# A change to a kernel

A Trainium2 kernel in raw Bass. Each change is traced through the code before it is run; then its result is given, and at the end why.

## The inputs

From the reference program:

~~~python
D_MODEL = 2048
BATCH = 1
SEQ = 256
DEPTH = 2
A_WIDTH = D_MODEL // 2
B_WIDTH = D_MODEL - A_WIDTH
A_GROUPS = 8
A_GROUP_DIM = A_WIDTH // A_GROUPS
CHUNK = 128
CONV_WIDTH = 3
ATTN_HEAD_DIM = 128
ATTN_HEADS = D_MODEL // ATTN_HEAD_DIM
DILATED_BRANCHES = ((128, 1), (512, 4), (2048, 16))
ATTN_BLOCK = 128
ROPE_THETA = 10000.0
FFN_DIM = 4 * D_MODEL
N_EVEN = (DEPTH + 1) // 2
N_ODD = DEPTH // 2
RMS_EPS = 1e-6
LN_EPS = 1e-5
ROPE_DIM = 64
Q_BLOCK = 128
NORM_EPS = 1e-6
NEG_INF = -1e30
DA_HEADS = 4
DA_QK_DIM = 64
DA_V_DIM = 128
DA_WIDTH = DA_HEADS * DA_V_DIM
DA_SUBLN_EPS = 1e-5
SW_HEADS = 16
SW_KV_HEADS = 2
SW_HEAD_DIM = 64
SW_WINDOW = 128
SW_WIDTH = SW_HEADS * SW_HEAD_DIM
SW_KV_WIDTH = SW_KV_HEADS * SW_HEAD_DIM
MLA_HEADS = 4
MLA_NOPE_DIM = 128
MLA_ROPE_DIM = 64
MLA_V_DIM = 128
MLA_Q_RANK = 512
MLA_KV_RANK = 512
MLA_WIDTH = MLA_HEADS * MLA_V_DIM
D_MIX = DA_WIDTH + SW_WIDTH + MLA_WIDTH
D_IN = 5952
_drawn_inputs = setup_inputs
def setup_inputs(seed=0):
    out = dict(first_inputs(seed))
    for name, value in second_inputs(seed + 1).items():
        if name != "x":
            out[name + "_2"] = value
    return out
def setup_inputs(seed=0):
    import zlib
    import numpy as np
    out = dict(_drawn_inputs(seed))
    spreads = {}
    factors = {'pre_norm_w_2': 3.189,
     'post_norm_w_2': 4.845,
     'diff_lambda_q1_2': 3.382,
     'diff_lambda_k1_2': 3.653,
     'diff_lambda_q2_2': 8.0,
     'diff_lambda_k2_2': 4.761,
     'diff_subln_w_2': 8.0,
     'sink_logits_2': 7.836,
     'mla_q_norm_w_2': 8.0,
     'mla_kv_norm_w_2': 8.0}
    for name, (base, spread) in spreads.items():
        noise = np.random.default_rng([zlib.crc32(name.encode()), seed]).standard_normal(out[name].shape)
        drawn = base * np.exp(spread * noise) if base else spread * noise
        out[name] = jnp.asarray(drawn.astype(out[name].dtype))
    for name, factor in factors.items():
        out[name] = (out[name] * factor).astype(out[name].dtype)
    return out
~~~

## The kernel

This version passes the check below. Parts that the changes do not touch are left out, as marked.

~~~python
import math
import numpy as np
import concourse.bass as bass
from concourse import mybir
from contextlib import ExitStack
F32 = mybir.dt.float32
F32R = mybir.dt.float32r
I32 = mybir.dt.int32
ACT = mybir.ActivationFunctionType
ALU = mybir.AluOpType
AXIS_X = mybir.AxisListType.X
P = 128
TOKENS = 256
TB = TOKENS // P
D = 2048
KB = D // P
UNITS = 16
LAYERS = 2
A_BLOCKS = 8
WIDE = 4 * P
KT_WIDE = UNITS // 4
INPUT_PIECES = [(0, 2), (2, 4), (4, 8), (8, 12), (12, 16)]
FIRST_PIECES = [(0, 1), (1, 2), (2, 4)]
HEADS = 16
FFN_QUARTERS = 4
DA_HEADS, SW_BLOCKS, MLA_HEADS = 4, 8, 4
# ... lines 27 to 33 left out
N_LATENT = 8
N_MLA = 2 * MLA_HEADS
N_LAYER2 = N_DA + N_KV + N_SW + N_LATENT + N_MLA + N_OUT
# ... lines 37 to 42 left out
C_LAYER2 = C_MLP1 + N_MLP
# ... lines 44 to 49 left out
FINAL_GROUPS = GROUPS * TB
# ... lines 51 to 58 left out
LATENT = 4
# ... lines 60 to 73 left out
def build(nc, stream, x_t, x_rows, columns, gains_post, lambdas, w_spatial, b_spatial, positions, tables, out):
    ctx = ExitStack()
    with ctx:
        def sb(name, shape, dt=F32):
            return ctx.enter_context(nc.sbuf_tensor(name, shape, dt))
        sems = {}
        def sem(name):
            if name not in sems:
                sems[name] = ctx.enter_context(nc.semaphore(name))
            return sems[name]
        with nc.sbuf_tensor("raw", [P, 4, UNITS * P], F32) as raw:
            pass
        w_low = sb("w_low", [P, 4, UNITS * P], F32R)
        w_high = sb("w_high", [P, 4, UNITS * P], F32R)
        with nc.sbuf_tensor("input_blocks", [P, 3 * KB // 4, 2, TOKENS], F32), nc.sbuf_tensor("gain", [P, D], F32) as gain:
            pass
        xs = sb("xs", [P, KB, 2, TOKENS], F32R)
        with nc.sbuf_tensor("x_squares", [P, KB, TOKENS], F32) as x_squares, \
                nc.sbuf_tensor("x_in", [P, KB, TOKENS], F32) as x_in:
# ... lines 93 to 95 left out
        with nc.sbuf_tensor("branch", [P, TB, D], F32) as branch:
            pass
        with nc.sbuf_tensor("latent", [P, 2 * LATENT, 2, TOKENS], F32R) as latent:
            pass
        with nc.sbuf_tensor("a_v", [P, TB, A_BLOCKS * P], F32) as a_v, \
                nc.sbuf_tensor("spatial", [P, A_BLOCKS, P], F32) as spatial, \
                nc.sbuf_tensor("bias_s", [P, A_BLOCKS, P], F32) as bias_s:
# ... lines 103 to 109 left out
        mask_causal = consts[:, 2 * P + COLS:2 * P + 2 * COLS]
        mask_window = consts[:, 2 * P + 2 * COLS:2 * P + 3 * COLS]
        rope1 = consts[:, 2 * P + 3 * COLS:].rearrange("p (a t) -> p a t", a=2)
        rope_q = rope1
        rope2 = sb("rope2", [P, 2, TOKENS])
        rope_s = sb("rope_s", [P, 2, TOKENS])
        y = sb("y", [P, 2, TOKENS])
        scaled = sb("scaled", [P, 2, TOKENS])
# ... lines 118 to 123 left out
        scale_lat = sb("scale_lat", [P, 2, TOKENS])
        swapped = sb("swapped", [P, TOKENS])
        turned = sb("turned", [P, TOKENS])
        q_t = sb("q_t", [P, TOKENS])
        k_t = sb("k_t", [P, TOKENS])
        v_t = sb("v_t", [P, TOKENS])
        v_four = sb("v_four", [P, TB, WIDE])
# ... lines 131 to 138 stand in the diff
        normed = source[:, 1, :]
# ... lines 140 to 147 left out
        def neg_max(bank, t=None):
            return small[:, 2 * bank:2 * bank + 2] if t is None else small[:, 2 * bank + t:2 * bank + t + 1]
        def denom(bank, t=None):
            return small[:, 4 + 2 * bank:6 + 2 * bank] if t is None else small[:, 4 + 2 * bank + t:5 + 2 * bank + t]
        def inverse(bank, t=None):
# ... lines 153 to 165 left out
        acc = [psum_bank(f"acc{i}") for i in range(4)]
# ... lines 167 to 172 left out
        high_ready, low_ready = sem("high_ready"), sem("low_ready")
        product_done, summed = sem("product_done"), sem("summed")
# ... lines 175 to 224 left out
        def _(pe):
# ... lines 226 to 282 left out
            def wide_unit(w, s, x, kt, a, part, n, bank, start, stop):
                return nc.tensor.matmul(acc[bank][:, :], x[:, kt, part, rows(n)], w[:, s, a * WIDE:(a + 1) * WIDE],
                                        start=start, stop=stop, skip_group_check=True)
# ... lines 286 to 338 left out
                def ready(kt, part):
                    if part == 0:
                        pe.wait_ge(sem("inner_ready"), split0 + max(kt + 1, KB - KT_WIDE))
# ... lines 342 to 367 left out
                    def ready(kt, part):
                        k = turned_at(half, kt // KT_WIDE)
                        pe.wait_ge(sem("xs_ready" if part else "xs_high"), inputs_at(n, k) - KT_WIDE + kt % KT_WIDE + 1)
# ... lines 371 to 391 left out
            def spread(r):
                pe.wait_ge(sem("root_ready"), r + 1)
                for n in range(TB):
                    mm = nc.tensor.matmul(extra[:, n * P:(n + 1) * P], root_of[:, n:n + 1].to_broadcast([P, P]), ident,
                                          start=True, stop=True, skip_group_check=True)
                mm.then_inc(sem("spread_done"), 1)
            def scores(u, bank, pairs, q_ready):
# ... lines 399 to 404 left out
                mm.then_inc(sem("scores_done"), 1)
            def turn_prob(u, bank, count=1):
                pe.wait_ge(sem("prob_ready"), u + count)
                for lo, to in ((0, 0), (P, P), (2 * P, 2 * P)):
                    mm = nc.tensor.transpose(score[bank][:, to:to + P], prob[:, bank, lo:lo + P], ident)
                mm.then_inc(sem("prob_turned"), count)
            def turn_value(v, o):
                pe.wait_ge(sem("v_scaled"), v + 1)
                pe.wait_ge(sem("out_read"), at(o))
                for n in range(TB):
# ... lines 415 to 424 stand in the diff
                a, b = part
# ... lines 426 to 501 left out
                def ready():
                    pe.wait_ge(sem("rotated"), 2 * hd + 2)
# ... lines 504 to 526 left out
                        pe.wait_ge(sem("v_four_ready"), TB * i + TB)
# ... lines 528 to 536 left out
            out_section(C_OUT1, 2, 80, ((2, 3), (0, 1)), C_OUT1 - 2, 5 * FINAL_GROUPS, hooks={
                0: {2: lambda: dilated_weigh(hd - 1), 6: lambda: dilated_scores(hd)},
# ... lines 539 to 546 stand in the diff
                    for j in range(2):
                        a = j * (P // 2)
                        scores(u0 + 2 * hd + j, j, [(q_t[a:a + P // 2, :], k_t[a:a + P // 2, :])], ready)
                def diff_stat(hd):
                    pe.wait_ge(sem("head_squared"), DA_HEADS * l + hd + 1)
                    pe.wait_ge(sem("scale_ready"), 5 + 7 * l + hd)
                    sum_over_features(head_sq, "stat_done")
# ... lines 554 to 569 stand in the diff
                        if j == 0 and hd > 1:
# ... lines 571 to 586 left out
                diff_weigh(hd)
# ... lines 588 to 594 stand in the diff
                def window_weigh(b):
# ... lines 596 to 598 left out
                def window(i, first):
                    for g in range(2):
# ... lines 601 to 607 left out
                        def ready():
                            pe.wait_ge(sem("rotated"), rot0 + 11 + b)
# ... lines 610 to 615 left out
                def latent_stat(k):
# ... lines 617 to 623 left out
                for i in range(N_LATENT):
                    hooks = {1: {14: lambda: window_turns(SW_BLOCKS - 1)}, LATENT + 2: {4: lambda: spread(r0 + 5)}}
                    product(c + i, i % 4, xs, hooks=hooks.get(i))
                    if i == 1:
# ... lines 628 to 683 stand in the diff
                act.wait_ge(landed[s], (c - s) * 4 + 16)
                nc.scalar.activation(w_high[:, s, 0:units * P], raw[:, s, 0:units * P], ACT.Copy)\
                    .then_inc(high_ready, 1)
            def ahead(c, s, units=UNITS):
                high(c + AHEAD, (s + AHEAD) % 4, units)
# ... lines 689 to 692 left out
            def passage(m, c, last_sum, gain_read):
                def turn(k):
# ... lines 695 to 750 left out
            def split_high(src, b, s):
                act.wait_ge(sem("source_ready"), src + 1)
                nc.scalar.activation(inner[:, b, 0], source[:, s, :], ACT.Copy).then_inc(sem("inner_high"), 1)
# ... lines 754 to 793 left out
                act.wait_ge(sem("rot_sin"), at(rot) if free is None else free)
                exchange(y[:, s % 2, :], half, to)
            def exchange(src, half, to=swapped):
                for a in range(0, P, half):
                    b = a + half if (a // half) % 2 == 0 else a - half
                    cp = nc.scalar.activation(to[a:a + half, :], src[b:b + half, :], ACT.Copy)
                cp.then_inc(sem("swapped_ready"), 1)
# ... lines 801 to 808 left out
            def copy_prob(u, bank, count=1):
                act.wait_ge(sem("prob_turned"), u + count)
                nc.scalar.activation(prob_t[:, bank, :], score[bank][:, 0:COLS], ACT.Copy)\
                    .then_inc(sem("prob_t_ready"), count)
            def copy_value(v, to):
                act.wait_ge(sem("v_turned"), v + 1)
                nc.scalar.activation(to[:, :, :], head_out[:, TOKENS:].rearrange("p (n f) -> p n f", n=TB), ACT.Copy)\
                    .then_inc(sem("v_ready"), 1)
# ... lines 817 to 877 left out
            def copy_four(i, banks, r, done, free):
                act.wait_ge(product_done, done)
                act.wait_ge(sem("root_ready"), r + 1)
                act.wait_ge(sem("head_done"), free)
                for n in range(TB):
                    nc.scalar.activation(v_four[:, n, :], acc[banks[n]][:, :], ACT.Copy, scale=root_of[:, n:n + 1])\
                        .then_inc(sem("v_four_ready"), 1)
# ... lines 885 to 915 left out
# ... lines 916 to 923 stand in the diff
                        .then_inc(sem("tanh_ready"), 1)
                def diff_square(hd):
                    act.wait_ge(sem("head_done"), done0 + hd + 1)
                    nc.scalar.activation(head_sq[:, :], head_out[:, 0:TOKENS], ACT.Square)\
                        .then_inc(sem("head_squared"), 1)
                def diff_copy(hd):
# ... lines 930 to 936 stand in the diff
                    swap(rot0 + 2 * hd, c, s, 32)
# ... lines 938 to 956 left out
# ... lines 957 to 963 stand in the diff
                def window(i, first):
# ... lines 965 to 982 left out
                c = c0 + N_DA + N_KV + N_SW
# ... lines 984 to 990 stand in the diff
                    if i % LATENT > 1:
                        act.wait_ge(sem("latent_added"), (2 * l + i // LATENT) * (LATENT - 2) + 1)
                    elif i or l:
                        act.wait_ge(sem("latent_counted"), 2 * l + i // LATENT)
                        act.wait_ge(sem("latent_added"), (2 * l + i // LATENT) * (LATENT - 2))
                    nc.scalar.activation(latent_sq[:, i % 2, :], scaled[:, i % 2, :], ACT.Square)\
                        .then_inc(sem("latent_squared"), 1)
# ... lines 998 to 1024 stand in the diff
            def root(r):
                pool.wait_ge(sem("mean_ready"), r + 1)
                pool.wait_ge(sem("spread_done"), at(r))
# ... lines 1028 to 1033 stand in the diff
            nc.gpsimd.affine_select(out=spatial[:, :, :], in_=spatial[:, :, :], compare_op=ALU.is_ge, fill=0.0, base=0,
# ... lines 1035 to 1046 left out
            for l in range(LAYERS):
# ... lines 1048 to 1050 left out
                for k in range(2):
                    first = N_LATENT * l + LATENT * k
# ... lines 1053 to 1064 left out
        def _(dve):
            V = nc.vector
            def low(c, s, units=UNITS):
                dve.wait_ge(high_ready, c + 1)
                V.tensor_tensor(w_low[:, s, 0:units * P], raw[:, s, 0:units * P], w_high[:, s, 0:units * P],
# ... lines 1070 to 1081 stand in the diff
            def mean(r, count, eps, stat_sem, value):
                dve.wait_ge(sem(stat_sem), value)
                dve.wait_ge(sem("root_ready"), at(r))
                V.tensor_scalar(mean_of, extra[:, TOKENS:TOKENS + TB], 1.0 / count, eps, ALU.mult, ALU.add)\
                    .then_inc(sem("mean_ready"), 1)
            def scale_out(r, copied, to):
                dve.wait_ge(sem("spread_done"), r + 1)
                V.tensor_copy(to, extra[:, 0:TOKENS]).then_inc(sem("scale_ready"), 1)
                dve.wait_ge(sem("scale_ready"), copied + 1)
# ... lines 1091 to 1172 left out
                def ready(g, n):
                    dve.wait_ge(sem("rows_out"), out0 + TB * g + n + 1)
# ... lines 1175 to 1188 left out
            def split_low(split, b, s):
                dve.wait_ge(sem("inner_high"), split + 1)
                V.tensor_tensor(inner[:, b, 1], source[:, s, :], inner[:, b, 0], ALU.subtract)\
                    .then_inc(sem("inner_ready"), 1)
# ... lines 1193 to 1275 left out
                V.tensor_tensor(scaled[:, 0, :], y[:, s % 2, :], table[:, 0, :], ALU.mult).then_inc(sem("rot_cos"), 1)
            def rotate(rot, cos, table, to, free):
                dve.wait_ge(sem("swapped_ready"), rot + 1)
                V.tensor_tensor(turned[:, :], swapped[:, :], table[:, 1, :], ALU.mult).then_inc(sem("rot_sin"), 1)
                dve.wait_ge(sem("rot_sin"), rot + 1)
                dve.wait_ge(sem("rot_cos"), cos + 1)
                free()
                V.tensor_tensor(to[:, :], scaled[:, 0, :], turned[:, :], ALU.add).then_inc(sem("rotated"), 1)
            def mask_max(u, bank, mask, scale, neg_sink=None):
                dve.wait_ge(sem("scores_done"), u + 1)
# ... lines 1286 to 1339 left out
            def gating(j, first):
# ... lines 1341 to 1344 left out
                if first:
# ... lines 1346 to 1352 left out
                    dve.wait_ge(sem("av_moments"), 2)
# ... lines 1354 to 1360 stand in the diff
                dve.wait_ge(sem("gc_ready"), j + 1)
                V.tensor_tensor(conv_in[:, 2:], scaled[:, 1, :], v_t[:, :], ALU.mult).then_inc(sem("conv_in_ready"), 1)
# ... lines 1363 to 1401 left out
            def link(op):
                chain[0] += 1
                op.then_inc(sem("setup"), 1)
                dve.wait_ge(sem("setup"), chain[0])
            round_to_int = 1.5 * 2.0 ** 23
            two_pi = 2 * math.pi
            pi_high = 6.28125
            pi_mid = float(np.float32(round((two_pi - pi_high) * 2 ** 22) / 2 ** 22))
            pi_low = float(np.float32(two_pi - pi_high - pi_mid))
            limit = float(np.nextafter(np.float32(math.pi), np.float32(0)))
# ... lines 1412 to 1424 stand in the diff
            dve.wait_ge(sem("lambdas_landed"), 16)
# ... lines 1426 to 1444 left out
            def four_chunks(c, r, copied, tables, done, count, query_bank):
# ... lines 1446 to 1479 left out
                        dve.wait_ge(sem("scores_done"), hd)
# ... lines 1481 to 1513 left out
            dve.wait_ge(sem("gains_ready"), 1)
# ... lines 1515 to 1524 stand in the diff
                    scale_by(scaled[:, 1, :], c, s, scale_pre[:, :], "gate_scaled")
                def gate_out(g, to=gate[:, :], used=0):
                    dve.wait_ge(sem("tanh_ready"), gate0 + g + 1)
                    dve.wait_ge(sem("source_ready"), 144 + gate0 + g - used)
                    V.scalar_tensor_tensor(out=to, in0=tanh_g[:, :], scalar=1.0, in1=scaled[:, 1, :],
                                           op0=ALU.add, op1=ALU.mult).then_inc(sem("gate_ready"), 1)
# ... lines 1531 to 1568 left out
                for hd in range(DA_HEADS):
                    c, s, p = c0 + 4 + 3 * hd, 3 * hd % 4, 3 * hd
                    def free():
                        dve.wait_ge(sem("scores_done"), u0 + 2 * hd)
# ... lines 1573 to 1589 left out
                        ahead(c, s)
# ... lines 1591 to 1597 stand in the diff
                c, hd = c0 + N_DA, DA_HEADS - 1
                def all_scored():
                    dve.wait_ge(sem("scores_done"), u0)
# ... lines 1601 to 1604 left out
                combine(hd)
# ... lines 1606 to 1612 stand in the diff
                split_low(split0 + hd - 1, hd - 1, 0)
# ... lines 1614 to 1620 stand in the diff
                def window(i, first):
                    for g in range(2):
# ... lines 1623 to 1625 left out
                            dve.wait_ge(sem("scores_done"), u0 + 8 + 2 * b)
# ... lines 1627 to 1629 left out
                        rotate(rot0 + 10 + b, cos0 + 10 + b, rope_s, q_t, free)
# ... lines 1631 to 1637 stand in the diff
                        gate_out(DA_HEADS + b)
# ... lines 1639 to 1649 left out
                for i in range(N_LATENT):
                    sum_halves(c + i, i % 4)
                    if i > 1:
                        dve.wait_ge(sem("latent_squared"), N_LATENT * l + i - 1)
                    if i < 2:
                        dve.wait_ge(sem("tanh_ready"), gate0 + 12)
# ... lines 1656 to 1662 stand in the diff
                                           in1=latent[:, i, 0, :], op0=ALU.mult, op1=ALU.subtract)\
# ... lines 1664 to 1668 left out
                    if i == LATENT + 1:
                        scale_out(r0 + 5, 9 + 7 * l, scale_lat[:, 0, :])
                        scaled_tables(rope2, rope_q, scale_lat[:, 0, :], "rope_q_scaled", l + 1)
# ... lines 1672 to 1719 stand in the diff
    at = [0]
    def put(columns):
        stream[at[0]] = columns.reshape(UNITS, P, P).transpose(1, 0, 2)
        at[0] += 1
    def blocks(w, first, count=1, width=P):
        for i in range(count):
            put(w[:, first + width * i:first + width * (i + 1)])
# ... lines 1727 to 1733 left out
    for first in range(width, 2 * width, WIDE):
        wide(w, first)
    for j in range(A_BLOCKS):
        for part in (3, 4, 2, 0):
# ... lines 1738 to 1753 left out
        for hd in range(4 * i, 4 * i + 4):
# ... lines 1755 to 1759 left out
    half = P // 2
    for layer in range(LAYERS):
        w = w_in_2[layer]
        wide(w, 1024)
        for hd in range(DA_HEADS):
# ... lines 1765 to 1770 left out
        for b in range(SW_BLOCKS):
            for first in (2048, 3328):
                put(np.concatenate([w[:, first + half * b:first + half * (b + 1)],
                                    w[:, first + half * (8 + b):first + half * (9 + b)]], 1))
# ... lines 1775 to 1786 stand in the diff
                order += list(range(first, first + half))
# ... lines 1788 to 1811 left out
    count = sum(((back >= 0) & (back % dilation == 0) & (back // dilation <= window // dilation)).astype(int)
                for window, dilation in ((128, 1), (512, 4), (2048, 16)))
# ... lines 1814 to 1818 left out
    half = P // 2
# ... lines 1820 to 1852 left out
~~~

## The check

Each version is built for the chip and then run in the instruction-level simulator with its race detector on. The run must end, and the outputs must be finite and agree with the reference within bounds. A version can fail by a data race, a semaphore race, a deadlock, NaN or inf, wrong values, a read of memory that it has not written, or a refusal by the build. The simulator fills memory that was never written with NaN and refuses most reads of bytes that still belong to an earlier tile.

## Change 1, to the kernel above

~~~diff
--- before.py
+++ after.py
@@ -131,8 +131,9 @@
         v_nat = v_four[:, :, 0:P]
         kw_t = sb("kw_t", [P, TOKENS])
         vw_nat = sb("vw_nat", [P, TB, P])
-        kr_t = sb("kr_t", [P, TOKENS])
-        qr_t = kw_t
+        kr_pair = sb("kr_pair", [P, 2, TOKENS])
+        mla_q, mla_k = [q_t[:, :], v_t[:, :]], [k_t[:, :], rope_s[:, 0, :]]
+        mla_qr = [kw_t[:, :], rope_s[:, 1, :]]
         gate = sb("gate", [P, TOKENS])
         diff_gates = [gate[:, :], rope_q[:, 0, :]]
         tanh_g = sb("tanh_g", [P, TOKENS])
@@ -415,10 +416,8 @@
                     mm = nc.tensor.transpose(head_out[:, TOKENS + n * P:TOKENS + (n + 1) * P],
                                              v_t[:, n * P:(n + 1) * P], ident)
                 mm.then_inc(sem("v_turned"), 1)
-            def weigh(u, bank, values, o, v=None, four=None, part=(0, P), count=1):
+            def weigh(u, bank, values, o, four=None, part=(0, P), count=1):
                 pe.wait_ge(sem("prob_t_ready"), u + count)
-                if v is not None:
-                    pe.wait_ge(sem("v_ready"), v + 1)
                 if four is not None:
                     pe.wait_ge(sem("v_four_ready"), TB * four + TB)
                 pe.wait_ge(sem("out_read"), at(o))
@@ -539,8 +538,8 @@
                 1: {3: lambda: turn_prob(hd, hd % 2), 4: lambda: dilated_weigh(hd)}})
             mlp_section(C_MLP1, 96, 3, 3, 3, 0, 6 * FINAL_GROUPS)
             for l in range(LAYERS):
-                c0, u0, o0, v0, r0 = C_LAYER2 + N_LAYER2 * l, 16 + 28 * l, 16 + 16 * l, 5 * l - DA_HEADS, 4 + 7 * l
-                rot0 = 32 + 22 * l
+                c0, u0, o0, v0, r0 = C_LAYER2 + N_LAYER2 * l, 16 + 28 * l, 16 + 16 * l, l, 4 + 7 * l
+                rot0 = 32 + 20 * l
                 def diff_scores(hd):
                     def ready():
                         pe.wait_ge(sem("rotated"), rot0 + 2 * hd + 2)
@@ -554,16 +553,16 @@
                 def diff_turns(hd):
                     turn_prob(u0 + 2 * hd, 0, count=2)
                 def diff_weigh(hd):
-                    weigh(u0 + 2 * hd, 0, v_four[:, :, hd * P:(hd + 1) * P], o0 + hd, four=HEADS // 4 + l, count=2)
-                out0, query_banks = (9 + l) * FINAL_GROUPS, {0: 2 - l, 1: 3, 2: 2 - l}
-                input_group(c0, 4 + l, (0, 1 + l), out0)
+                    weigh(u0 + 2 * hd, 0, v_four[:, :, hd * P:(hd + 1) * P], o0 + hd, four=HEADS // 4 + 2 * l, count=2)
+                out0, query_banks = (9 + l) * FINAL_GROUPS, {0: 2, 1: 3, 2: 2}
+                input_group(c0, 4 + l, (0, 1), out0)
                 pe.wait_ge(sem("rows_out"), out0 + FINAL_GROUPS)
                 for hd in range(DA_HEADS):
                     for j in range(3):
                         p = 3 * hd + j
                         c = c0 + 4 + p
                         if p == 4:
-                            pe.wait_ge(sem("v_four_ready"), TB * (HEADS // 4 + l + 1))
+                            pe.wait_ge(sem("v_four_ready"), TB * (HEADS // 4 + 2 * l + 1))
                         freed = c - 1 if p in (2, 3) else c - 2 if p == 5 else None
                         product(c, p % 4, xs, bank=query_banks.get(p, p % 4), freed=freed,
                                 hooks={0: lambda: spread(r0)} if p == 1 else None)
@@ -588,7 +587,7 @@
                 product(c + 3, 3, xs, units=1)
                 def last_diff_stat():
                     diff_stat(hd)
-                    turn_value(v0 + DA_HEADS, o0 + hd)
+                    turn_value(v0, o0 + hd)
                 def window_turns(b):
                     for j in range(2):
                         turn_prob(u0 + 8 + 2 * b + j, j)
@@ -628,56 +627,69 @@
                         window_weigh(SW_BLOCKS - 1)
                     if i == LATENT:
                         latent_stat(0)
-                def latent_products(c, s, hd):
-                    s2 = (s + 2) % 4
-                    where = [acc[s][:, 0:TOKENS], acc[s][:, TOKENS:], acc[s2][:, 0:TOKENS], acc[s2][:, TOKENS:]]
-                    base = [0, LATENT, LATENT, 0]
+                def latent_products(c, s, where, base, freed, hook=None):
                     pe.wait_ge(high_ready, c + 1)
-                    pe.wait_ge(summed, c - 1)
+                    pe.wait_ge(*freed)
                     pe.wait_ge(sem("latent_ready"), 2 * LATENT * (l + 1))
-                    for m in range(4):
+                    for m in range(len(where)):
                         for kt in range(LATENT):
                             w = w_high[:, s, (LATENT * m + kt) * P:(LATENT * m + kt + 1) * P]
                             for part in range(2):
                                 nc.tensor.matmul(where[m], w, latent[:, base[m] + kt, part, :],
                                                  start=(m % 2 == 0 and kt == 0 and part == 0), stop=False,
                                                  skip_group_check=True)
+                    if hook:
+                        hook()
                     pe.wait_ge(low_ready, c + 1)
-                    for m in range(4):
+                    for m in range(len(where)):
                         for kt in range(LATENT):
                             w = w_low[:, s, (LATENT * m + kt) * P:(LATENT * m + kt + 1) * P]
                             mm = nc.tensor.matmul(where[m], w, latent[:, base[m] + kt, 0, :], start=False,
                                                   stop=(kt == LATENT - 1), skip_group_check=True)
                     mm.then_inc(product_done, 1)
-                def mla_turns(hd):
-                    turn_value(v0 + 5 + hd, o0 + 12 + hd)
-                    turn_prob(u0 + 24 + hd, hd % 2)
+                def halves(*banks):
+                    return [acc[b][:, a:a + TOKENS] for b in banks for a in (0, TOKENS)]
+                def latent_values(c, s, banks, hook):
+                    pe.wait_ge(high_ready, c + 1)
+                    for a in range(LATENT):
+                        for part in (0, 1):
+                            for n in range(TB):
+                                wide_unit(w_high, s, latent, LATENT + a, a, part, n, banks[n], a == 0 and part == 0, False)
+                    hook()
+                    pe.wait_ge(low_ready, c + 1)
+                    for a in range(LATENT):
+                        for n in range(TB):
+                            mm = wide_unit(w_low, s, latent, LATENT + a, a, 0, n, banks[n], False, a == LATENT - 1)
+                    mm.then_inc(product_done, 1)
+                def mla_scores(first):
+                    for hd in (first, first + 1):
+                        def ready():
+                            pe.wait_ge(sem("rotated"), rot0 + 19 + hd // 2)
+                            pe.wait_ge(sem("nope_ready"), MLA_HEADS * l + hd + 1)
+                        scores(u0 + 24 + hd, hd % 2, [(mla_q[hd % 2], mla_k[hd % 2]),
+                                                      (mla_qr[hd // 2], kr_pair[:, hd % 2, :])], ready)
+                def mla_turns(first):
+                    for hd in (first, first + 1):
+                        turn_prob(u0 + 24 + hd, hd % 2)
                 def mla_weigh(hd):
-                    weigh(u0 + 24 + hd, hd % 2, v_nat, o0 + 12 + hd, v=v0 + 5 + hd)
-                def mla_scores(hd):
-                    a = (hd % 2) * (P // 2)
-                    def ready():
-                        pe.wait_ge(sem("rotated"), rot0 + 19 + hd)
-                        pe.wait_ge(sem("nope_ready"), MLA_HEADS * l + hd + 1)
-                    scores(u0 + 24 + hd, hd % 2, [(q_t, k_t), (qr_t[a:a + P // 2, :], kr_t[a:a + P // 2, :])], ready)
+                    weigh(u0 + 24 + hd, hd % 2, v_four[:, :, hd * P:(hd + 1) * P], o0 + 12 + hd, four=HEADS // 4 + 2 * l + 1)
                 c = c + N_LATENT
-                for hd in range(MLA_HEADS):
-                    hooks = {15: lambda: mla_scores(hd - 1)} if hd > 1 else {} if hd else {
-                        12: lambda: latent_stat(1)}
-                    if hd > 1:
-                        hooks[9] = lambda: mla_weigh(hd - 2)
-                    product(c + 2 * hd, (2 * hd) % 4, xs, hooks=hooks)
-                    if hd == 0:
-                        spread(r0 + 6)
-                    if hd == 1:
-                        mla_scores(0)
-                    latent_products(c + 2 * hd + 1, (2 * hd + 1) % 4, hd)
-                    if hd:
-                        mla_turns(hd - 1)
-                hd = MLA_HEADS - 1
-                out_section(c + N_MLA, 4 + l, 160 + KB * l, ((0, 2), (1, 3)), c + N_MLA - 1, out0 + FINAL_GROUPS, hooks={
-                    0: {2: lambda: mla_weigh(hd - 1), 4: lambda: mla_scores(hd)},
-                    1: {2: lambda: mla_turns(hd), 4: lambda: mla_weigh(hd)}})
+                product(c, 0, xs, hooks={12: lambda: latent_stat(1)})
+                spread(r0 + 6)
+                latent_products(c + 1, 1, halves(1), (0, 0), (summed, c - 2))
+                latent_products(c + 2, 2, halves(2, 3), (0, LATENT, 0, LATENT), (summed, c))
+                pe.wait_ge(summed, c + 2)
+                latent_values(c + 3, 3, (0, 1), lambda: mla_scores(0))
+                pe.wait_ge(sem("nope_ready"), MLA_HEADS * l + 2)
+                product(c + 4, 0, xs, bank=2, freed=c + 2)
+                mla_turns(0)
+                latent_products(c + 5, 1, halves(0, 1), (0, LATENT, 0, LATENT),
+                                (sem("v_four_ready"), TB * (HEADS // 4 + 2 * l + 2)), lambda: mla_weigh(0))
+                product(c + 6, 2, xs, bank=3, freed=c + 2, hooks={4: lambda: mla_weigh(1), 15: lambda: mla_scores(2)})
+                product(c + 7, 3, xs, bank=2, freed=c + 5)
+                mla_turns(2)
+                out_section(c + N_MLA, 4 + l, 160 + KB * l, ((0, 1), (2, 3)), c + N_MLA - 1, out0 + FINAL_GROUPS, hooks={
+                    0: {4: lambda: mla_weigh(2)}, 1: {2: lambda: mla_weigh(3)}})
         @block.scalar
         def _(act):
             def high(c, s, units=UNITS):
@@ -916,8 +928,8 @@
             out_section(C_OUT1, 2, ((2, 3), (0, 1)), 5 * FINAL_GROUPS, C_MLP1)
             mlp_section(C_MLP1, 80, 3, 6 * FINAL_GROUPS)
             for l in range(LAYERS):
-                c0, u0, o0, v0 = C_LAYER2 + N_LAYER2 * l, 16 + 28 * l, 16 + 16 * l, 5 * l - DA_HEADS
-                rot0, gate0, src0, done0 = 32 + 22 * l, 16 * l, 144 + 16 * l, 16 + 24 * l
+                c0, u0, o0, v0 = C_LAYER2 + N_LAYER2 * l, 16 + 28 * l, 16 + 16 * l, l
+                rot0, gate0, src0, done0, r0 = 32 + 20 * l, 16 * l, 144 + 16 * l, 16 + 24 * l, 4 + 7 * l
                 def gate_tanh(g):
                     act.wait_ge(sem("gate_scaled"), gate0 + g + 1)
                     nc.scalar.activation(tanh_g[:, :], scaled[:, 1, :], ACT.Tanh, scale=0.5)\
@@ -930,7 +942,7 @@
                     copy_prob(u0 + 2 * hd, 0, count=2)
                 ahead(c0 + 2, 2)
                 ahead(c0 + 3, 3)
-                copy_four(HEADS // 4 + l, (0, 1 + l), 4 + 7 * l, c0 + 4, done0)
+                copy_four(HEADS // 4 + 2 * l, (0, 1), 4 + 7 * l, c0 + 4, done0)
                 for hd in range(DA_HEADS):
                     c, s = c0 + 4 + 3 * hd, 3 * hd % 4
                     ahead(c, s)
@@ -957,7 +969,7 @@
                 swap(rot0 + 9, c + 2, 2, 32)
                 diff_square(hd)
                 ahead(c + 3, 3)
-                copy_value(v0 + DA_HEADS, vw_nat)
+                copy_value(v0, vw_nat)
                 def window_copies(b):
                     for j in range(2):
                         copy_prob(u0 + 8 + 2 * b + j, j)
@@ -984,7 +996,7 @@
                 for i in range(N_LATENT):
                     if i == 1:
                         window_copies(SW_BLOCKS - 1)
-                    ahead(c + i, i % 4)
+                    ahead(c + i, i % 4, 2 * LATENT if i == N_LATENT - 2 else UNITS)
                     act.wait_ge(sem("latent_scaled"), N_LATENT * l + i + 1)
                     nc.scalar.activation(latent[:, i, 0, :], scaled[:, i % 2, :], ACT.Copy,
                                          scale=latent_gain(l, i)).then_inc(sem("latent_high"), 1)
@@ -998,27 +1010,36 @@
                     if i == 1:
                         split_high(src0 + 11, 11, 0)
                 c = c + N_LATENT
-                for hd in range(MLA_HEADS):
-                    s = (2 * hd) % 4
-                    if hd > 1:
-                        split_high(src0 + 10 + hd, 10 + hd, 0)
-                    if hd:
-                        exp_scores(u0 + 23 + hd, (hd - 1) % 2)
-                    ahead(c + 2 * hd, s)
-                    gate_tanh(12 + hd)
-                    act.wait_ge(product_done, c + 2 * hd + 2)
-                    act.wait_ge(sem("rot_sin"), rot0 + 18 + hd)
-                    exchange(acc[(s + 3) % 4][:, TOKENS:], 32)
-                    if hd:
-                        copy_value(v0 + 4 + hd, v_nat)
-                        copy_prob(u0 + 23 + hd, (hd - 1) % 2)
-                    ahead(c + 2 * hd + 1, s + 1)
+                ahead(c, 0)
+                gate_tanh(12)
+                for pair in range(2):
+                    act.wait_ge(product_done, c + 2)
+                    act.wait_ge(sem("rot_sin"), rot0 + 18 + pair)
+                    exchange(acc[1][:, pair * TOKENS:(pair + 1) * TOKENS], 32)
+                ahead(c + 1, 1)
+                ahead(c + 2, 2)
+                ahead(c + 3, 3)
+                exp_scores(u0 + 24, 0)
+                exp_scores(u0 + 25, 1)
+                copy_four(HEADS // 4 + 2 * l + 1, (0, 1), r0 + 6, c + 4, done0 + DA_HEADS)
+                ahead(c + 4, 0)
+                gate_tanh(13)
+                copy_prob(u0 + 24, 0)
+                copy_prob(u0 + 25, 1)
+                ahead(c + 5, 1)
+                split_high(src0 + 12, 12, 0)
+                split_high(src0 + 13, 13, 0)
+                ahead(c + 6, 2)
+                exp_scores(u0 + 26, 0)
+                exp_scores(u0 + 27, 1)
+                gate_tanh(14)
+                ahead(c + 7, 3)
+                gate_tanh(15)
+                copy_prob(u0 + 26, 0)
+                copy_prob(u0 + 27, 1)
                 split_high(src0 + 14, 14, 0)
-                exp_scores(u0 + 27, 1)
-                copy_value(v0 + 8, v_nat)
-                copy_prob(u0 + 27, 1)
                 split_high(src0 + 15, 15, 0)
-                out_section(c + N_MLA, 4 + l, ((0, 2), (1, 3)), (10 + l) * FINAL_GROUPS,
+                out_section(c + N_MLA, 4 + l, ((0, 1), (2, 3)), (10 + l) * FINAL_GROUPS,
                             None if l else C_LAYER2 + N_LAYER2)
         @block.gpsimd
         def _(pool):
@@ -1028,6 +1049,7 @@
                 nc.gpsimd.tensor_tensor(root_of, mean_of, minus_half[:, :], ALU.pow).then_inc(sem("root_ready"), 1)
             nc.gpsimd.memset(minus_half[:, :], -0.5).then_inc(sem("half_set"), 1)
             nc.gpsimd.memset(conv_in[:, 0:2], 0.0).then_inc(sem("pad_set"), 1)
+            nc.gpsimd.memset(kr_pair[:, :, :], 0.0).then_inc(sem("pad_set"), 1)
             pool.wait_ge(sem("half_set"), 1)
             root(0)
             pool.wait_ge(sem("spatial_landed"), 16)
@@ -1070,12 +1092,12 @@
                                 ALU.subtract).then_inc(low_ready, 1)
             def ahead(c, s, units=UNITS):
                 low(c + AHEAD, (s + AHEAD) % 4, units)
-            def sum_halves(c, s, bank=None):
+            def sum_halves(c, s, bank=None, count=1):
                 dve.wait_ge(product_done, c + 1)
                 V.tensor_reduce(y[:, s % 2, :],
                                 acc[s if bank is None else bank][:, :].rearrange("p (a t) -> p t a", a=2),
                                 AXIS_X, ALU.add)\
-                    .then_inc(summed, 1)
+                    .then_inc(summed, count)
             def scale_by(to, c, s, scale, done):
                 dve.wait_ge(summed, c + 1)
                 V.tensor_tensor(to, y[:, s % 2, :], scale, ALU.mult).then_inc(sem(done), 1)
@@ -1354,7 +1376,7 @@
                     V.tensor_scalar(av_var, av_moments[:, 1:4:2], LN_EPS, None, ALU.add).then_inc(sem("av_var_ready"), 1)
                     dve.wait_ge(sem("av_root_ready"), 1)
                     dve.wait_ge(sem("bias_landed"), 16)
-                    dve.wait_ge(sem("pad_set"), 1)
+                    dve.wait_ge(sem("pad_set"), 2)
                 sum_halves(c + 1, 1)
                 scale_by(scaled[:, 1, :], c + 1, 1, scale_pre[:, :], "bx_scaled")
                 dve.wait_ge(sem("bx_scaled"), j + 1)
@@ -1412,13 +1434,13 @@
             link(V.tensor_copy(kw_t[:, :], gate[:, :].bitcast(I32)))
             link(V.tensor_scalar(kw_t[:, :], kw_t[:, :], column(INV_FREQ), None, ALU.mult))
             for i, (turn, shift) in enumerate(((0.25, math.pi / 2), (0.0, 0.0))):
-                link(V.tensor_scalar(kr_t[:, :], kw_t[:, :], 1.0 / two_pi, turn, ALU.mult, ALU.add))
-                link(V.tensor_scalar(kr_t[:, :], kr_t[:, :], round_to_int, None, ALU.add))
-                link(V.tensor_scalar(kr_t[:, :], kr_t[:, :], round_to_int, None, ALU.subtract))
-                link(V.scalar_tensor_tensor(out=rope2[:, i, :], in0=kr_t[:, :], scalar=-pi_high, in1=kw_t[:, :],
+                link(V.tensor_scalar(turned[:, :], kw_t[:, :], 1.0 / two_pi, turn, ALU.mult, ALU.add))
+                link(V.tensor_scalar(turned[:, :], turned[:, :], round_to_int, None, ALU.add))
+                link(V.tensor_scalar(turned[:, :], turned[:, :], round_to_int, None, ALU.subtract))
+                link(V.scalar_tensor_tensor(out=rope2[:, i, :], in0=turned[:, :], scalar=-pi_high, in1=kw_t[:, :],
                                             op0=ALU.mult, op1=ALU.add))
                 for part in (-pi_mid, -pi_low):
-                    link(V.scalar_tensor_tensor(out=rope2[:, i, :], in0=kr_t[:, :], scalar=part, in1=rope2[:, i, :],
+                    link(V.scalar_tensor_tensor(out=rope2[:, i, :], in0=turned[:, :], scalar=part, in1=rope2[:, i, :],
                                                 op0=ALU.mult, op1=ALU.add))
                 link(V.tensor_scalar(rope2[:, i, :], rope2[:, i, :], shift, limit, ALU.add, ALU.min))
                 V.tensor_scalar(rope2[:, i, :], rope2[:, i, :], -limit, None, ALU.max).then_inc(sem("angle_ready"), 1)
@@ -1515,10 +1537,10 @@
             out_section(C_OUT1, 2, ((2, 3), (0, 1)), 5 * FINAL_GROUPS, 3, C_MLP1)
             mlp_section(C_MLP1, 96, 60, 3, 3, 0, 6 * FINAL_GROUPS, 4)
             for l in range(LAYERS):
-                c0, u0, o0, v0, r0 = C_LAYER2 + N_LAYER2 * l, 16 + 28 * l, 16 + 16 * l, 5 * l - DA_HEADS, 4 + 7 * l
-                rot0, gate0, split0, done0, sd0 = 32 + 22 * l, 16 * l, 160 + 16 * l, 16 + 24 * l, DA_HEADS * l
+                c0, u0, o0, v0, r0 = C_LAYER2 + N_LAYER2 * l, 16 + 28 * l, 16 + 16 * l, l, 4 + 7 * l
+                rot0, gate0, split0, done0, sd0 = 32 + 20 * l, 16 * l, 160 + 16 * l, 16 + 24 * l, DA_HEADS * l
                 cos0 = 32 + 18 * l
-                four_chunks(c0, r0, 4 + 7 * l, rope2, "rope2_scaled", l + 1, 2 - l)
+                four_chunks(c0, r0, 4 + 7 * l, rope2, "rope2_scaled", l + 1, 2)
                 def gate_in(c, s, g):
                     if g:
                         dve.wait_ge(sem("tanh_ready"), gate0 + g)
@@ -1591,7 +1613,7 @@
                     ahead(c + 1, (s + 1) % 4)
                     if hd > 1:
                         split_low(split0 + hd - 2, hd - 2, 0)
-                    sum_halves(c + 2, (s + 2) % 4, bank=2 - l if p == 0 else None)
+                    sum_halves(c + 2, (s + 2) % 4, bank=2 if p == 0 else None)
                     gate_in(c + 2, s, hd)
                     diff_maxima(hd)
                     ahead(c + 2, (s + 2) % 4)
@@ -1606,7 +1628,7 @@
                 rotate(rot0 + 8, cos0 + 8, rope_s, kw_t, all_scored)
                 ahead(c, 0, units=1)
                 sum_halves(c + 1, 1)
-                dve.wait_ge(sem("v_turned"), v0 + DA_HEADS)
+                dve.wait_ge(sem("v_turned"), v0)
                 scale_by(v_t[:, :], c + 1, 1, scale_pre[:, :], "v_scaled")
                 diff_finish(hd - 1)
                 ahead(c + 1, 1)
@@ -1614,7 +1636,13 @@
                 sum_halves(c + 2, 2)
                 rotate_cos(c + 2, 2, rope_s)
                 ahead(c + 2, 2)
-                rotate(rot0 + 9, cos0 + 9, rope_s, kr_t, all_scored)
+                dve.wait_ge(sem("swapped_ready"), rot0 + 10)
+                V.tensor_tensor(turned[:, :], swapped[:, :], rope_s[:, 1, :], ALU.mult).then_inc(sem("rot_sin"), 1)
+                dve.wait_ge(sem("rot_sin"), rot0 + 10)
+                dve.wait_ge(sem("rot_cos"), cos0 + 10)
+                for i, half in enumerate((slice(0, P // 2), slice(P // 2, P))):
+                    op = V.tensor_tensor(kr_pair[half, i, :], scaled[half, 0, :], turned[half, :], ALU.add)
+                op.then_inc(sem("rotated"), 1)
                 sum_halves(c + 3, 3)
                 ahead(c + 3, 3)
                 diff_mean(hd)
@@ -1631,7 +1659,7 @@
                         sum_halves(c + 1, 2 * g + 1)
                         gate_in(c + 1, 1, DA_HEADS + b)
                         if lone:
-                            dve.wait_ge(sem("v_ready"), v0 + DA_HEADS + 1)
+                            dve.wait_ge(sem("v_ready"), v0 + 1)
                             diff_finish(DA_HEADS - 1)
                         else:
                             finish(DA_HEADS + b - 1, DA_HEADS + b - 1, done0 + DA_HEADS + 2 * b)
@@ -1656,7 +1684,7 @@
                     scale_by(scaled[:, i % 2, :], c + i, i, scale_pre[:, :], "latent_scaled")
                     if i == 1:
                         finish(11, 11, done0 + DA_HEADS + 2 * SW_BLOCKS)
-                    ahead(c + i, i % 4)
+                    ahead(c + i, i % 4, 2 * LATENT if i == N_LATENT - 2 else UNITS)
                     dve.wait_ge(sem("latent_high"), N_LATENT * l + i + 1)
                     dve.wait_ge(sem("latent_scaled"), N_LATENT * l + i + 1)
                     V.scalar_tensor_tensor(out=latent[:, i, 1, :], in0=scaled[:, i % 2, :], scalar=latent_gain(l, i),
@@ -1672,48 +1700,73 @@
                 mla_gates = [gate[:, :], step[:, 0, :]]
                 def mla_finish(hd):
                     finish(12 + hd, 12 + hd, done0 + 21 + hd, mla_gates[hd % 2])
+                def mla_gate_in(k, hd, bank, count=1):
+                    sum_halves(c + k, k % 4, bank, count)
+                    gate_in(c + k, k % 4, 12 + hd)
+                def mla_gate_out(hd):
+                    gate_out(12 + hd, mla_gates[hd % 2], int(hd > 0))
+                def mla_ropes():
+                    dve.wait_ge(sem("scores_done"), u0 + 24)
+                    for pair in range(2):
+                        dve.wait_ge(sem("swapped_ready"), rot0 + 19 + pair)
+                        V.tensor_tensor(turned[:, :], swapped[:, :], rope_q[:, 1, :], ALU.mult).then_inc(sem("rot_sin"), 1)
+                        V.tensor_tensor(scaled[:, 0, :], acc[1][:, pair * TOKENS:(pair + 1) * TOKENS], rope_q[:, 0, :],
+                                        ALU.mult).then_inc(summed if pair else sem("qr_cos"), 1)
+                        dve.wait_ge(*((summed, c + 2) if pair else (sem("qr_cos"), l + 1)))
+                        dve.wait_ge(sem("rot_sin"), rot0 + 19 + pair)
+                        V.tensor_tensor(mla_qr[pair], scaled[:, 0, :], turned[:, :], ALU.add).then_inc(sem("rotated"), 1)
+                def mla_nopes(k, first, banks):
+                    dve.wait_ge(product_done, c + k + 1)
+                    dve.wait_ge(sem("scores_done"), u0 + 24 + first)
+                    for hd, bank in zip((first, first + 1), banks):
+                        V.tensor_tensor(mla_q[hd % 2], acc[bank][:, 0:TOKENS], scale_lat[:, 0, :], ALU.mult)
+                        V.tensor_tensor(mla_k[hd % 2], acc[bank][:, TOKENS:], scale_lat[:, 1, :], ALU.mult)\
+                            .then_inc(sem("nope_ready"), 1)
+                def mla_max(hd):
+                    mask_max(u0 + 24 + hd, hd % 2, mask_causal, 192.0 ** -0.5)
+                def mla_normalise(hd):
+                    normalise(u0 + 24 + hd, hd % 2)
+                def mla_low(hd):
+                    split_low(split0 + 12 + hd, 12 + hd, 0)
                 c = c + N_LATENT
                 mean(r0 + 6, LATENT * P, NORM_EPS, "latent_counted", 2 * l + 2)
-                for hd in range(MLA_HEADS):
-                    s = (2 * hd) % 4
-                    s3 = (s + 3) % 4
-                    if hd > 1:
-                        mla_finish(hd - 2)
-                    if hd:
-                        mask_max(u0 + 23 + hd, (hd - 1) % 2, mask_causal, 192.0 ** -0.5)
-                    if hd > 1:
-                        split_low(split0 + 10 + hd, 10 + hd, 0)
-                    sum_halves(c + 2 * hd, s)
-                    gate_in(c + 2 * hd, s, 12 + hd)
-                    if hd:
-                        normalise(u0 + 23 + hd, (hd - 1) % 2)
-                    ahead(c + 2 * hd, s)
-                    gate_out(12 + hd, mla_gates[hd % 2], int(hd > 0))
-                    if hd == 0:
-                        scale_out(r0 + 6, 10 + 7 * l, scale_lat[:, 1, :])
-                    c_u = c + 2 * hd + 1
-                    dve.wait_ge(product_done, c_u + 1)
-                    dve.wait_ge(sem("swapped_ready"), rot0 + 19 + hd)
-                    dve.wait_ge(sem("scores_done"), u0 + 24 + hd)
-                    V.tensor_tensor(q_t[:, :], acc[s + 1][:, 0:TOKENS], scale_lat[:, 0, :], ALU.mult)
-                    V.tensor_tensor(k_t[:, :], acc[s + 1][:, TOKENS:], scale_lat[:, 1, :], ALU.mult)\
-                        .then_inc(sem("nope_ready"), 1)
-                    V.tensor_tensor(turned[:, :], swapped[:, :], rope_q[:, 1, :], ALU.mult).then_inc(sem("rot_sin"), 1)
-                    dve.wait_ge(sem("v_turned"), v0 + 5 + hd)
-                    V.tensor_tensor(v_t[:, :], acc[s3][:, 0:TOKENS], scale_lat[:, 1, :], ALU.mult)\
-                        .then_inc(sem("v_scaled"), 1)
-                    V.tensor_tensor(scaled[:, 0, :], acc[s3][:, TOKENS:], rope_q[:, 0, :], ALU.mult).then_inc(summed, 1)
-                    dve.wait_ge(summed, c_u + 1)
-                    dve.wait_ge(sem("rot_sin"), rot0 + 19 + hd)
-                    V.tensor_tensor(qr_t[:, :], scaled[:, 0, :], turned[:, :], ALU.add).then_inc(sem("rotated"), 1)
-                    ahead(c_u, s + 1)
+                mla_gate_in(0, 0, 0)
+                ahead(c, 0)
+                mla_gate_out(0)
+                scale_out(r0 + 6, 10 + 7 * l, scale_lat[:, 1, :])
+                mla_ropes()
+                ahead(c + 1, 1)
+                mla_nopes(2, 0, (2, 3))
+                ahead(c + 2, 2)
+                mla_max(0)
+                mla_max(1)
+                ahead(c + 3, 3)
+                mla_normalise(0)
+                mla_normalise(1)
+                mla_gate_in(4, 1, 2, 3)
+                ahead(c + 4, 0)
+                mla_gate_out(1)
+                mla_finish(0)
+                mla_nopes(5, 2, (0, 1))
+                mla_low(0)
+                ahead(c + 5, 1)
+                mla_finish(1)
+                mla_low(1)
+                mla_max(2)
+                mla_max(3)
+                ahead(c + 6, 2)
+                mla_normalise(2)
+                mla_normalise(3)
+                mla_gate_in(6, 2, 3, 2)
+                mla_gate_out(2)
+                mla_gate_in(7, 3, 2)
+                ahead(c + 7, 3)
+                mla_gate_out(3)
                 mla_finish(2)
-                mask_max(u0 + 27, 1, mask_causal, 192.0 ** -0.5)
-                split_low(split0 + 14, 14, 0)
-                normalise(u0 + 27, 1)
+                mla_low(2)
                 mla_finish(3)
-                split_low(split0 + 15, 15, 0)
-                out_section(c + N_MLA, 4 + l, ((0, 2), (1, 3)), (10 + l) * FINAL_GROUPS,
+                mla_low(3)
+                out_section(c + N_MLA, 4 + l, ((0, 1), (2, 3)), (10 + l) * FINAL_GROUPS,
                             None if l else 11, None if l else C_LAYER2 + N_LAYER2)
 def weight_stream(w_in_ab, w_out_ab, w_qkv, w_o, w_up, w_down, w_in_2, w_uq_2, w_ukv_2, w_out_2):
     stream = np.zeros((LOADED, P, UNITS, P), np.float32)
@@ -1775,12 +1828,21 @@
         blocks(w, 4352, LATENT)
         blocks(w, 4864, LATENT)
         uq, ukv = w_uq_2[layer], w_ukv_2[layer]
-        for hd in range(MLA_HEADS):
-            blocks(w, 5440 + P * hd)
-            pair = [192 * (2 * (hd // 2) + i) + P for i in range(2)]
-            put(np.concatenate([uq[:, 192 * hd:192 * hd + P], ukv[:, 256 * hd:256 * hd + P],
-                                ukv[:, 256 * hd + P:256 * (hd + 1)],
-                                np.concatenate([uq[:, a:a + half] for a in pair], 1)]))
+        part = P + half
+        ropes = [np.concatenate([uq[:, part * hd + P:part * (hd + 1)] for hd in (i, i + 1)], 1) for i in (0, 2)]
+        nopes = [[x for hd in (i, i + 1) for x in (uq[:, part * hd:part * hd + P], ukv[:, 2 * P * hd:2 * P * hd + P])]
+                 for i in (0, 2)]
+        gates = [w[:, 5440 + P * hd:5440 + P * (hd + 1)] for hd in range(MLA_HEADS)]
+        put(gates[0])
+        put(np.concatenate([*ropes, np.zeros((D - 2 * WIDE, P), np.float32)]))
+        put(np.concatenate(nopes[0]))
+        values = np.concatenate([ukv[:, 2 * P * hd + P:2 * P * (hd + 1)] for hd in range(MLA_HEADS)], 1)
+        stream[at[0]] = values.reshape(KT_WIDE, P, WIDE).transpose(1, 0, 2).reshape(P, UNITS, P)
+        at[0] += 1
+        put(gates[1])
+        put(np.concatenate(nopes[1]))
+        put(gates[2])
+        put(gates[3])
         order = list(range(512))
         for b in range(SW_BLOCKS):
             for first in (512 + half * b, 512 + half * (8 + b)):
~~~

### Trace

1. Hunks in order.
- Buffers: `kr_t` and `qr_t` are removed and `kr_pair` [128,2,256] is added. `mla_q` is `q_t`/`v_t`, `mla_k` is `k_t`/`rope_s[:,0]`, `mla_qr` is `kw_t`/`rope_s[:,1]`.
- `weigh` loses its `v_ready` wait.
- PE indices: `v0 = l`, `rot0 = 32+20l`, `four` index 4+2l, banks (0,1) and 2 in both layers; `turn_value(v0)`.
- PE MLA part: eight chunks c..c+7 on acc0–3, touching `summed`, `nope_ready`, `rotated`, `v_four_ready`.
- ACT: the same indices, 8 units at i=6, two `exchange` calls on acc[1], a second `copy_four`.
- Pool: memset of `kr_pair`, a second `pad_set` increment.
- DVE: `sum_halves` gains `count`; `pad_set` wait becomes 2; setup uses `turned`; the same indices; `kr_pair` halves are written; 8 units at i=6; new MLA sequence with `qr_cos`.
- Host: new chunk order, still eight chunks.

2. `kr_pair`. Both Pool memsets increment `pad_set` and DVE waits for 2, so only both together release it, before DVE's later writes. DVE writes `kr_pair[0:64,0]` and `kr_pair[64:128,1]`; the other halves keep the zeros. Both SBUF inputs of each add start at the same partition (0, then 64), so the cross-quadrant hang is not armed. `rotated` rides on the second add of DVE's FIFO queue. Head 1 meets `kr_pair[:,1]`, whose zero rows 0–63 cancel head 0's rope rows.

3. Counters. Rotations per layer: 8 diff, `kw_t`, `kr_pair`, 8 window, 2 MLA = 20, equal to the `rot0` stride. `rot_cos` stays at 18 a layer. `v_scaled`, `v_turned` and `v_ready` now rise once a layer: `turn_value(l)` waits l+1 and DVE waits `v_ready` l+1. `copy_four` runs with indices 4, 5 (l=0) and 6, 7 (l=1); the wait `TB*(4+2l+2)` is 12 and 16, the end of indices 5 and 7. `qr_cos` rises once a layer and is awaited at l+1. All agree.

4. `summed`, with c the first MLA chunk and the count at c on entry. The gate of chunk c gives c+1, rope pair 1 gives c+2, `mla_gate_in(4,1,2,3)` gives c+5, `(6,2,3,2)` gives c+7, the last gives c+8. `scale_by` waits c+1, c+5, c+7, c+8, each reached exactly. The printed PE waits are c−2, c, c+2, and `freed` c+2, c+5; none lies inside a jump. The body of `product` is left out.

5. Bank reuse by PE.
- c+1 writes acc1, last used by chunk c−3 (i=5); `(summed, c-2)` frees it.
- c+2 writes acc2, acc3, used by c−2 and c−1; `(summed, c)` frees them.
- c+3 writes acc0, acc1 behind `pe.wait_ge(summed, c + 2)`. That increment sits on DVE's last acc1 read, which follows `swapped_ready` rot0+20, so ACT's reads are over too.
- c+4 (acc2) and c+6 (acc3) follow `nope_ready` 4l+2.
- c+5 (acc0, acc1) follows `v_four_ready`.
- c+7 (acc2) has `freed=c+5`.
- The out section's (0,1) follows `mla_scores(2)`, which waits `nope_ready` 4l+4.

In each bank `start` is set only for even m and the odd m writes disjoint columns with cleared bits. That is the first idiom of the Trainium skill's "PSUM — Partial Sum Buffer".

6. Short conversion. `latent_products(c+1)` has two outputs and reads units 0–7. The 8-unit call at i=6 converts chunk c−2+AHEAD, which is c+1 for AHEAD=3. The definition of AHEAD is left out.

7. The two rope reads of acc[1], l=0, rot0=32, `rot_sin` and `swapped_ready` at 50 on entry. `acc[1]` is one bank; `halves(1)` places pair 0 in columns 0–255 and pair 1 in 256–511.
- ACT pair 0: waits `product_done` c+2 and `rot_sin` 50, reads acc1[:,0:256] in four 32-partition copies, `swapped_ready` becomes 51.
- DVE pair 0: waits 51, writes `turned`, `rot_sin` becomes 51. Its next instruction is `V.tensor_tensor(scaled[:, 0, :], acc[1][:, 0:256], rope_q[:, 0, :], ...)`, increments `qr_cos`, and spans all 128 partitions.
- ACT pair 1: `act.wait_ge(sem("rot_sin"), rot0 + 18 + pair)` is 51, then `exchange` reads acc1[:,256:512] on all four quadrants in turn.

Does anything order ACT's pair-1 reads against DVE's pair-0 read? ACT waits only for `product_done` and `rot_sin` 51, which fires on the instruction before the PSUM read. `qr_cos` has only DVE as a waiter. Of ACT's two exchanges, DVE's read waits only for the first, through `swapped_ready` 51. One increment therefore sets both engines onto acc1 together. The Trainium skill's "PSUM — Partial Sum Buffer" states that a ScalarE read and a VectorE read of one bank and quadrant collide, disjoint columns included. The removed loop held DVE's reads of `acc[s3]` behind the only exchange on that bank, and the next exchange used another bank. The new pair of accesses is an unordered bank conflict, present on every schedule.

8. A neighbour in `mla_ropes`: pair 1 rewrites `turned` and `scaled[:,0]` right after pair 0's add read them. The wait between, `swapped_ready` 52, derives from `rot_sin` 51 and not from the add. Only DVE's FIFO queue orders this write-after-read. It is a possible second report and comes after step 7.

9. Borrowed buffers. `kw_t` and `rope_s[:,1]` are written after `scores_done` u0+24. `mla_nopes` waits u0+24, then u0+26, before rewriting `q_t`, `v_t`, `k_t`, `rope_s[:,0]`, so heads 0 and 1 are scored first. `v_t` was last read by `turn_value`, earlier in PE's matmul order than those scores. `copy_four` waits `head_done` done0+4, past the diff weighs, and `mla_weigh` waits for its index. The rebuilding of `rope_s` for l=1 is in lines left out. In setup, each read of `turned` is linked and its first access is a write.

10. Progress. `mla_scores(0)` needs `rotated` 51 and `nope_ready` 1, 2; DVE supplies `rotated` after `product_done` c+2 and `nope_ready` after c+3, both of which PE issued earlier. `low_ready` c+4 comes from `ahead(c,0)`. `mla_turns(0)` needs both normalises, which need only ACT's exps, placed before `copy_four`. `mla_gate_out(1..3)` wait `source_ready` 156, 157, 158, delivered by finishes 11, 12, 13 earlier in DVE's stream. `mla_weigh(1)` needs `out_read` from `mla_finish(0)`, which needs only `mla_weigh(0)`. The printed lines form no cycle.

11. Host layout. Rope chunk: two [512,128] blocks plus 1024 zero rows give 2048. Nope chunks: q, k, q, k with bases (0,4,0,4). Values: [512,512] laid out as four k-blocks of 512 columns, matching `w[:, s, a*WIDE:(a+1)*WIDE]` against `latent[:, 4+a]`. These match. SBUF grows by 1 KiB a partition.

12. Weighing. Counters, bank frees and layouts close. The first fault met, in layer 0's MLA part, is ACT's second `exchange` and DVE's pair-0 cosine product reading acc[1] with no order between them. The same-engine rewrite of step 8 ranks second and is only possible. The forecast is a data race through a PSUM bank conflict.

Verdict before the run: it fails with a data race (chance of passing: 24 in 100).

### Result

The version failed with a data race.

~~~text
PsumBankConflict: PSUM bank conflict (core 0): Activation READ(acc1) and the earlier DVE READ(acc1) both use PSUM bank 1, partitions 32-63, and nothing orders them: the earlier instruction is DVE instruction #2054 and engine Activation is only synchronized with DVE instructions through #2053.
Prior Instruction I-26067 : DVE TensorTensor out=[dt.float32@scaled_set:[[512, 128], [1, 256]]] in=[dt.float32@acc1_set:[[512, 128], [1, 256]], dt.float32@consts_set+1408:[[1920, 128], [1, 256]]] op=AluOpType.mult  update:S[qr_cos]++1
Current Instruction I-21032 : ACT Activation wait:S[rot_sin]>=51 out=[dt.float32@swapped_set:[[256, 32], [1, 256]]] in=[dt.float32@acc1_set+16640:[[512, 32], [1, 256]], 0, 1, 0] func=ActivationFunctionType.Copy 
~~~

## Trying a fix

Step 7 found this fault: DVE #2054 is pair 0's cosine product, which increments `qr_cos`. ACT's `exchange` of pair 1 waits only for `rot_sin` 51, hence DVE #2053. Its read of partitions 32-63 needs pair 0's `qr_cos` count as well.

~~~diff
--- before.py
+++ after.py
@@ -1016,4 +1016,6 @@
                     act.wait_ge(product_done, c + 2)
                     act.wait_ge(sem("rot_sin"), rot0 + 18 + pair)
+                    if pair:
+                        act.wait_ge(sem("qr_cos"), l + 1)
                     exchange(acc[1][:, pair * TOKENS:(pair + 1) * TOKENS], 32)
                 ahead(c + 1, 1)
~~~

ACT's second `exchange` now starts after DVE's pair-0 read, and DVE's pair-1 read already waits for that exchange through `swapped_ready`. `qr_cos` rises once a layer and needs only the first exchange, so the wait adds no cycle. The other printed bank handovers and counts agree. What remains is a second fault behind the first, in the left-out waits of `product`, `scores` or `out_section`, or in the new MLA values. Passing is more likely than not. Chance of passing: 77 in 100.

The patched version failed with a data race.

~~~text
RaceCondition: Single-core race (core 0)
WRITE(turned) without proper synchronization with prior op READ(turned) which is DVE instruction #2055, but this WRITE is only synchronized with DVE instructions through #2054.
Prior Instruction I-26072 : DVE TensorTensor wait:S[rot_sin]>=51 out=[dt.float32@kw_t_set:[[256, 128], [1, 256]]] in=[dt.float32@scaled_set:[[512, 128], [1, 256]], dt.float32@turned_set:[[256, 128], [1, 256]]] op=AluOpType.add  update:S[rotated]++1
Current Instruction I-26074 : DVE TensorTensor wait:S[swapped_ready]>=52 out=[dt.float32@turned_set:[[256, 128], [1, 256]]] in=[dt.float32@swapped_set:[[256, 128], [1, 256]], dt.float32@consts_set+1664:[[1920, 128], [1, 256]]] op=AluOpType.mult  update:S[rot_sin]++1
~~~

### A second try, on top of the first

The run shows the first fault gone; a second one it hid now shows, the neighbour of step 8. Instruction #2055 is pair 0's add: it reads `turned` and writes `kw_t`. The current write is pair 1's product, waiting for `swapped_ready` 52. That count comes from ACT's second `exchange`, which waits for `rot_sin` 51 and `qr_cos`, hence DVE only through #2054. The detector does not take DVE's queue order as enough. The change set this off by running both rope pairs back to back. Pair 1 must wait for `rotated` rot0 + 19, 51 in layer 0, which also protects `scaled[:,0]`. The same slip is likely where `mla_finish` rewrites `source` soon after `mla_low` read it; its body rests on left-out lines. There a wait for the previous block's `inner_ready` supplies the order.

~~~diff
--- before.py
+++ after.py
@@ -1702,4 +1702,6 @@
                 mla_gates = [gate[:, :], step[:, 0, :]]
                 def mla_finish(hd):
+                    if hd:
+                        dve.wait_ge(sem("inner_ready"), split0 + 12 + hd)
                     finish(12 + hd, 12 + hd, done0 + 21 + hd, mla_gates[hd % 2])
                 def mla_gate_in(k, hd, bank, count=1):
@@ -1712,4 +1714,6 @@
                     for pair in range(2):
                         dve.wait_ge(sem("swapped_ready"), rot0 + 19 + pair)
+                        if pair:
+                            dve.wait_ge(sem("rotated"), rot0 + 19)
                         V.tensor_tensor(turned[:, :], swapped[:, :], rope_q[:, 1, :], ALU.mult).then_inc(sem("rot_sin"), 1)
                         V.tensor_tensor(scaled[:, 0, :], acc[1][:, pair * TOKENS:(pair + 1) * TOKENS], rope_q[:, 0, :],
~~~

Pair 0's add brings `rotated` to rot0 + 19, so waiting for it orders both buffer rewrites. `mla_low(hd - 1)` brings `inner_ready` to split0 + 12 + hd before `mla_finish(hd)`. Both counts come from DVE instructions issued earlier, so no cycle arises. The other reuses of `y`, `scaled[:,1]` and the gates have later own-engine waits between them. The risk is another same-engine hazard in left-out helper bodies, or a wrong value; passing is likelier than failing. Chance of passing: 74 in 100.

The patched version passed the check.

The run confirms that the patched version orders both reported pairs; it was not run on a chip. The first try looked for what remained only in left-out lines or in the values; the second fault was in the printed `mla_ropes`, where step 8 had placed it. The patch gives up the overlap of ACT's second `exchange` with DVE's pair-0 read of `acc[1]`, and it makes DVE wait for its own earlier instructions at two places; the chunks, banks and buffers of the change stay. The `inner_ready` wait guards against a guess at the left-out body of `finish`: no run reported that place, so the runs do not show that it is needed, and it may be more order than the check asks for. The printed code shows no other place to mend.

## Why change 1 failed

The rule is in the Trainium skill's "PSUM — Partial Sum Buffer": two engines on one bank and quadrant collide, read against read and disjoint columns included. On a chip an overlap raises the collision error and can return wrong data. The old loop had one `exchange` per head, DVE's read of that bank followed `swapped_ready`, and the next `exchange` used another bank.

The second fault has its own rule. For compute instructions such as these, the checker wants a semaphore path from a read to a later write of the same bytes, even within one engine, where an explicit drain serves too. In the old loop a head had a single rope product, and many waits lay between its add and the next head's rewrite of `turned`. The added `rotated` wait supplies the order that the check required; the runs do not show that a chip would get this rewrite wrong.

The trace in hindsight. Steps 7 and 8 decided it. Step 7 named the pair, the bank and the `rot_sin` value of the first report; step 8's second suspicion was reported once the first fault was cured. Steps 4, 6 and 9 rested on left-out lines (the body of `product`, AHEAD, the rebuilding of `rope_s`), and step 10 on unprinted counts. The patched version leaves those places unchanged, except that `mla_finish` has one more wait, and its pass settles them for the simulator only.

To carry over. When two engines access one PSUM bank and quadrant, as ScalarE and VectorE do here after two results were packed into `acc[1]`, check for each pair of accesses that one of them is ordered after the other has completed. The wait, direct or through other waits, must count the earlier access itself or an increment ordered after it, not the instruction before it. Disjoint columns give no protection within a bank and quadrant. Then check the scratch buffers that the two results share: to satisfy this check a rewrite by a compute instruction such as these needs a semaphore path from their last reader, even on the same engine, where an explicit drain serves too.
